# First-layer output projection regrouped from four 256-column to two 512-column weight chunks, with new slot tags for the split weights

A Trainium2 kernel in Tile, reviewed for correctness before it was run.

## The reference

~~~python
import jax, jax.numpy as jnp
from jax import lax
import numpy as np
import math
D_MODEL = 1024
BATCH = 1
SEQ = 1024
DEPTH = 1
MIX_WIDTH = D_MODEL
HEAD_DIM = 64
ATTN_WIDTH = MIX_WIDTH // 2
N_Q_HEADS = ATTN_WIDTH // HEAD_DIM
N_KV_HEADS = 2
KV_WIDTH = N_KV_HEADS * HEAD_DIM
TOK_WIDTH = MIX_WIDTH - ATTN_WIDTH
N_TOK_HEADS = TOK_WIDTH // HEAD_DIM
N_IN = ATTN_WIDTH + 2 * KV_WIDTH + 2 * TOK_WIDTH
CHUNK = 128
Q_BLOCK = 128
GRID_W = 64
ROPE_THETA = 10000.0
D_FF = 2816
CONV_W = 3
N_MOD = 6
EPS = 1e-6
def rmsnorm(x, g):
    xf = x.astype(jnp.float32)
    y = xf * lax.rsqrt(jnp.mean(xf * xf, axis=-1, keepdims=True) + EPS)
    return (y * g.astype(jnp.float32)).astype(x.dtype)
def axial_rope_tables(seq_len):
    rows = seq_len // GRID_W
    row_id = jnp.broadcast_to(jnp.arange(rows)[:, None], (rows, GRID_W)).reshape(-1).astype(jnp.float32)
    col_id = jnp.broadcast_to(jnp.arange(GRID_W)[None, :], (rows, GRID_W)).reshape(-1).astype(jnp.float32)
    axis_dim = HEAD_DIM // 2
    inv_freq = jnp.power(jnp.float32(ROPE_THETA), -jnp.arange(0, axis_dim, 2, dtype=jnp.float32) / axis_dim)
    ang_r = row_id[:, None] * inv_freq[None, :]
    ang_c = col_id[:, None] * inv_freq[None, :]
    ang = jnp.concatenate([ang_r, ang_r, ang_c, ang_c], axis=-1)
    return jnp.cos(ang), jnp.sin(ang)
def rotate_half(a):
    a1, a2 = jnp.split(a, 2, axis=-1)
    return jnp.concatenate([-a2, a1], axis=-1)
def apply_axial_rope(x, cos, sin):
    xr, xc = jnp.split(x, 2, axis=-1)
    rot = jnp.concatenate([rotate_half(xr), rotate_half(xc)], axis=-1)
    return x * cos + rot * sin
def block_attention(q, k, v):
    B, S = q.shape[0], q.shape[1]
    groups = N_Q_HEADS // N_KV_HEADS
    nb = S // Q_BLOCK
    qb = q.reshape(B, nb, Q_BLOCK, N_KV_HEADS, groups, HEAD_DIM).transpose(1, 0, 2, 3, 4, 5)
    scale = jnp.float32(HEAD_DIM ** -0.5)
    def one_block(qi):
        s = jnp.einsum('bqkgd,bskd->bkgqs', qi, k, preferred_element_type=jnp.float32) * scale
        p = jax.nn.softmax(s, axis=-1)
        return jnp.einsum('bkgqs,bskd->bqkgd', p.astype(v.dtype), v)
    ob = lax.map(one_block, qb)
    return ob.transpose(1, 0, 2, 3, 4, 5).reshape(B, S, ATTN_WIDTH)
def chunked_token_mlp(z, g_v, w_s, b_s):
    B, S = z.shape[0], z.shape[1]
    nc = S // CHUNK
    z = jax.nn.gelu(z)
    u, v = jnp.split(z, 2, axis=-1)
    v = rmsnorm(v.reshape(B, S, N_TOK_HEADS, HEAD_DIM), g_v)
    v = v.reshape(B, nc, CHUNK, N_TOK_HEADS, HEAD_DIM)
    mixed = jnp.einsum('hpq,bcqhd->bcphd', w_s, v) + b_s.T[None, None, :, :, None]
    out = u.reshape(B, nc, CHUNK, N_TOK_HEADS, HEAD_DIM) * mixed
    return out.reshape(B, S, TOK_WIDTH)
def conv_glu_ffn(h, w_up, w_conv, b_conv, w_down):
    z = h @ w_up
    zp = jnp.pad(z, ((0, 0), (1, 1), (0, 0)))
    z = zp[:, :-2] * w_conv[0] + zp[:, 1:-1] * w_conv[1] + zp[:, 2:] * w_conv[2] + b_conv
    a, b = jnp.split(z, 2, axis=-1)
    return (jax.nn.silu(a) * b) @ w_down
def first_inputs(seed: int = 0) -> dict:
    key = jax.random.key(seed)
    ks = jax.random.split(key, 24)
    f32 = jnp.float32
    L, D = DEPTH, D_MODEL
    def nrm(k, shape, scale):
        return jax.random.normal(k, shape, f32) * scale
    def gain(k, shape):
        return 1.0 + 0.05 * jax.random.normal(k, shape, f32)
    return {
        "x": nrm(ks[0], (BATCH, SEQ, D), 1.0),
        "c": nrm(ks[1], (BATCH, D), 1.0),
        "w_ada": nrm(ks[2], (L, D, N_MOD * D), 0.5 * D ** -0.5),
        "b_ada": nrm(ks[3], (L, N_MOD * D), 0.01),
        "g_norm1": gain(ks[4], (L, D)),
        "w_in": nrm(ks[5], (L, D, N_IN), D ** -0.5),
        "g_q": gain(ks[6], (L, HEAD_DIM)),
        "g_k": gain(ks[7], (L, HEAD_DIM)),
        "g_tok_v": gain(ks[8], (L, HEAD_DIM)),
        "w_s": nrm(ks[9], (L, N_TOK_HEADS, CHUNK, CHUNK), CHUNK ** -0.5),
        "b_s": 1.0 + nrm(ks[10], (L, N_TOK_HEADS, CHUNK), 0.01),
        "g_attn_out": gain(ks[11], (L, ATTN_WIDTH)),
        "g_tok_out": gain(ks[12], (L, TOK_WIDTH)),
        "w_out": nrm(ks[13], (L, MIX_WIDTH, D), MIX_WIDTH ** -0.5),
        "g_norm2": gain(ks[14], (L, D)),
        "w_up": nrm(ks[15], (L, D, 2 * D_FF), D ** -0.5),
        "w_conv": nrm(ks[16], (L, CONV_W, 2 * D_FF), CONV_W ** -0.5),
        "b_conv": nrm(ks[17], (L, 2 * D_FF), 0.01),
        "w_down": nrm(ks[18], (L, D_FF, D), D_FF ** -0.5),
        "g_final": gain(ks[19], (D,)),
    }
def first_block(x, c, w_ada, b_ada, g_norm1, w_in, g_q, g_k, g_tok_v, w_s, b_s,
              g_attn_out, g_tok_out, w_out, g_norm2, w_up, w_conv, b_conv, w_down, g_final):
    B, S, _ = x.shape
    cos, sin = axial_rope_tables(S)
    cos = cos.astype(x.dtype)[None, :, None, :]
    sin = sin.astype(x.dtype)[None, :, None, :]
    mod_all = jnp.einsum('bd,ldm->lbm', jax.nn.silu(c), w_ada) + b_ada[:, None, :]
    for l in range(DEPTH):
        sh1, sc1, gt1, sh2, sc2, gt2 = jnp.split(mod_all[l][:, None, :], N_MOD, axis=-1)
        h = rmsnorm(x, g_norm1[l]) * (1.0 + sc1) + sh1
        proj = h @ w_in[l]
        q, k, v, z = jnp.split(
            proj, [ATTN_WIDTH, ATTN_WIDTH + KV_WIDTH, ATTN_WIDTH + 2 * KV_WIDTH], axis=-1)
        q = rmsnorm(q.reshape(B, S, N_Q_HEADS, HEAD_DIM), g_q[l])
        k = rmsnorm(k.reshape(B, S, N_KV_HEADS, HEAD_DIM), g_k[l])
        q = apply_axial_rope(q, cos, sin)
        k = apply_axial_rope(k, cos, sin)
        v = v.reshape(B, S, N_KV_HEADS, HEAD_DIM)
        attn = block_attention(q, k, v)
        tok = chunked_token_mlp(z, g_tok_v[l], w_s[l], b_s[l])
        mixed = jnp.concatenate(
            [rmsnorm(attn, g_attn_out[l]), rmsnorm(tok, g_tok_out[l])], axis=-1)
        x = x + gt1 * (mixed @ w_out[l])
        h = rmsnorm(x, g_norm2[l]) * (1.0 + sc2) + sh2
        x = x + gt2 * conv_glu_ffn(h, w_up[l], w_conv[l], b_conv[l], w_down[l])
    return rmsnorm(x, g_final)
SSM_D_INNER = D_MODEL
SSM_HEAD_DIM = 64
SSM_HEADS = SSM_D_INNER // SSM_HEAD_DIM
SSM_GROUPS = 4
SSM_STATE = 128
SSM_CONV = 4
SSM_CHUNK = 128
SSM_CONV_DIM = SSM_D_INNER + 2 * SSM_GROUPS * SSM_STATE
ATT_D = D_MODEL
ATT_HEAD_DIM = 64
ATT_HEADS = ATT_D // ATT_HEAD_DIM
ATT_BLOCK = 128
RMS_EPS = 1e-6
IN_SPLITS = (SSM_D_INNER, SSM_CONV_DIM, SSM_HEADS, ATT_D, ATT_D, ATT_D, ATT_HEADS, ATT_D, D_MODEL, D_MODEL)
IN_COLS = SSM_D_INNER + SSM_CONV_DIM + SSM_HEADS + 4 * ATT_D + ATT_HEADS + 2 * D_MODEL
def _offsets(sizes):
    out, acc = [], 0
    for s in sizes[:-1]:
        acc += s
        out.append(acc)
    return out
def _rmsnorm(x, g):
    xf = x.astype(jnp.float32)
    y = xf * lax.rsqrt(jnp.mean(xf * xf, axis=-1, keepdims=True) + RMS_EPS) * g.astype(jnp.float32)
    return y.astype(x.dtype)
def _causal_dwconv(u, w, b):
    y = lax.conv_general_dilated(u, w[:, None, :].astype(u.dtype), window_strides=(1,),
                                 padding=((SSM_CONV - 1, 0),),
                                 dimension_numbers=('NWC', 'WIO', 'NWC'),
                                 feature_group_count=u.shape[-1])
    return y + b.astype(u.dtype)
def _ssd_chunked(xs, dt, a, b_mat, c_mat, d_skip):
    bsz, seqlen, n_heads, p = xs.shape
    g, n = b_mat.shape[2], b_mat.shape[3]
    r = n_heads // g
    nc = seqlen // SSM_CHUNK
    q = SSM_CHUNK
    xdt = (xs * dt[..., None]).reshape(bsz, nc, q, g, r, p)
    bc = b_mat.reshape(bsz, nc, q, g, n)
    cc = c_mat.reshape(bsz, nc, q, g, n)
    da_cs = jnp.cumsum((dt * a).reshape(bsz, nc, q, g, r), axis=2)
    causal = jnp.tril(jnp.ones((q, q), dtype=bool))
    seg = da_cs[:, :, :, None] - da_cs[:, :, None, :]
    decay = jnp.exp(jnp.where(causal[None, None, :, :, None, None], seg, -jnp.inf))
    cb = jnp.einsum('bclgn,bcsgn->bclsg', cc, bc)
    y_diag = jnp.einsum('bclsgr,bcsgrp->bclgrp', cb[..., None] * decay, xdt)
    to_end = jnp.exp(da_cs[:, :, -1:] - da_cs)
    states = jnp.einsum('bcsgn,bcsgrp->bcgrpn', bc, xdt * to_end[..., None])
    chunk_decay = jnp.exp(da_cs[:, :, -1])
    def step(carry, inp):
        st, dec = inp
        return carry * dec[..., None, None] + st, carry
    init = jnp.zeros((bsz, g, r, p, n), states.dtype)
    _, prev = lax.scan(step, init, (jnp.moveaxis(states, 1, 0), jnp.moveaxis(chunk_decay, 1, 0)))
    prev = jnp.moveaxis(prev, 0, 1)
    y_off = jnp.einsum('bclgn,bcgrpn->bclgrp', cc, prev) * jnp.exp(da_cs)[..., None]
    y = (y_diag + y_off).reshape(bsz, seqlen, n_heads, p)
    return y + xs * d_skip[:, None]
def _forgetting_attention(q, k, v, log_f):
    seqlen = q.shape[2]
    scale = ATT_HEAD_DIM ** -0.5
    fcum = jnp.cumsum(log_f, axis=-1)
    outs = []
    for blk in range(seqlen // ATT_BLOCK):
        q0, q1 = blk * ATT_BLOCK, (blk + 1) * ATT_BLOCK
        s = jnp.einsum('bhqd,bhkd->bhqk', q[:, :, q0:q1], k[:, :, :q1]).astype(jnp.float32) * scale
        s = s + fcum[:, :, q0:q1, None] - fcum[:, :, None, :q1]
        qpos = q0 + jnp.arange(ATT_BLOCK)
        kpos = jnp.arange(q1)
        s = jnp.where(kpos[None, :] <= qpos[:, None], s, -jnp.inf)
        prob = jax.nn.softmax(s, axis=-1)
        outs.append(jnp.einsum('bhqk,bhkd->bhqd', prob.astype(v.dtype), v[:, :, :q1]))
    return jnp.concatenate(outs, axis=2)
def _hybrid_layer(x, pre_g, w_in, conv_w, conv_b, dt_bias, a_log, d_skip, ssm_norm_g,
                  fgate_b, w_branch_ssm, w_branch_att, w_out, post_g):
    bsz, seqlen, _ = x.shape
    f32 = jnp.float32
    h = _rmsnorm(x, pre_g)
    proj = jnp.einsum('bld,de->ble', h, w_in)
    z_ssm, xbc, dt_raw, q, k, v, f_raw, z_att, g_ssm, g_att = jnp.split(proj, _offsets(IN_SPLITS), axis=-1)
    xbc = jax.nn.silu(_causal_dwconv(xbc, conv_w, conv_b))
    gn = SSM_GROUPS * SSM_STATE
    xs, b_ssm, c_ssm = jnp.split(xbc, [SSM_D_INNER, SSM_D_INNER + gn], axis=-1)
    dt = jax.nn.softplus(dt_raw.astype(f32) + dt_bias.astype(f32))
    a = -jnp.exp(a_log.astype(f32))
    y = _ssd_chunked(xs.astype(f32).reshape(bsz, seqlen, SSM_HEADS, SSM_HEAD_DIM), dt, a,
                     b_ssm.astype(f32).reshape(bsz, seqlen, SSM_GROUPS, SSM_STATE),
                     c_ssm.astype(f32).reshape(bsz, seqlen, SSM_GROUPS, SSM_STATE),
                     d_skip.astype(f32))
    yg = (y.reshape(bsz, seqlen, SSM_D_INNER) * jax.nn.silu(z_ssm.astype(f32)))
    yg = yg.reshape(bsz, seqlen, SSM_GROUPS, SSM_D_INNER // SSM_GROUPS)
    yg = yg * lax.rsqrt(jnp.mean(yg * yg, axis=-1, keepdims=True) + RMS_EPS)
    y_ssm = (yg.reshape(bsz, seqlen, SSM_D_INNER) * ssm_norm_g.astype(f32)).astype(x.dtype)
    def heads(t):
        return t.reshape(bsz, seqlen, ATT_HEADS, ATT_HEAD_DIM).transpose(0, 2, 1, 3)
    log_f = jax.nn.log_sigmoid(f_raw.astype(f32) + fgate_b.astype(f32)).transpose(0, 2, 1)
    o = _forgetting_attention(heads(q), heads(k), heads(v), log_f)
    o = o.transpose(0, 2, 1, 3).reshape(bsz, seqlen, ATT_D)
    y_att = (o.astype(f32) * jax.nn.silu(z_att.astype(f32))).astype(x.dtype)
    p_ssm = jnp.einsum('ble,ed->bld', y_ssm, w_branch_ssm)
    p_att = jnp.einsum('ble,ed->bld', y_att, w_branch_att)
    merged = jax.nn.sigmoid(g_ssm) * p_ssm + jax.nn.sigmoid(g_att) * p_att
    out = jnp.einsum('bld,de->ble', merged, w_out)
    return x + _rmsnorm(out, post_g)
def second_inputs(seed: int = 0) -> dict:
    key = jax.random.key(seed)
    ks = jax.random.split(key, 16)
    f32 = jnp.float32
    nl = DEPTH
    nrm = jax.random.normal
    x = nrm(ks[0], (BATCH, SEQ, D_MODEL), f32)
    pre_norm_g = 1.0 + 0.05 * nrm(ks[1], (nl, D_MODEL), f32)
    w_in = nrm(ks[2], (nl, D_MODEL, IN_COLS), f32) * D_MODEL ** -0.5
    conv_w = nrm(ks[3], (nl, SSM_CONV, SSM_CONV_DIM), f32) * SSM_CONV ** -0.5
    conv_b = 0.02 * nrm(ks[4], (nl, SSM_CONV_DIM), f32)
    dt0 = jnp.exp(jax.random.uniform(ks[5], (nl, SSM_HEADS), f32, minval=math.log(1e-3), maxval=math.log(1e-1)))
    dt_bias = dt0 + jnp.log(-jnp.expm1(-dt0))
    a_log = jnp.log(jax.random.uniform(ks[6], (nl, SSM_HEADS), f32, minval=1.0, maxval=16.0))
    d_skip = 1.0 + 0.1 * nrm(ks[7], (nl, SSM_HEADS), f32)
    ssm_norm_g = 1.0 + 0.05 * nrm(ks[8], (nl, SSM_D_INNER), f32)
    fgate_b = jax.random.uniform(ks[9], (nl, ATT_HEADS), f32, minval=1.0, maxval=4.0)
    w_branch_ssm = nrm(ks[10], (nl, SSM_D_INNER, D_MODEL), f32) * SSM_D_INNER ** -0.5
    w_branch_att = nrm(ks[11], (nl, ATT_D, D_MODEL), f32) * ATT_D ** -0.5
    w_out = nrm(ks[12], (nl, D_MODEL, D_MODEL), f32) * D_MODEL ** -0.5
    post_norm_g = 1.0 + 0.05 * nrm(ks[13], (nl, D_MODEL), f32)
    return {'x': x, 'pre_norm_g': pre_norm_g, 'w_in': w_in, 'conv_w': conv_w, 'conv_b': conv_b,
            'dt_bias': dt_bias, 'a_log': a_log, 'd_skip': d_skip, 'ssm_norm_g': ssm_norm_g,
            'fgate_b': fgate_b, 'w_branch_ssm': w_branch_ssm, 'w_branch_att': w_branch_att,
            'w_out': w_out, 'post_norm_g': post_norm_g}
def second_block(x, pre_norm_g, w_in, conv_w, conv_b, dt_bias, a_log, d_skip, ssm_norm_g,
              fgate_b, w_branch_ssm, w_branch_att, w_out, post_norm_g):
    for i in range(DEPTH):
        x = _hybrid_layer(x, pre_norm_g[i], w_in[i], conv_w[i], conv_b[i], dt_bias[i], a_log[i],
                          d_skip[i], ssm_norm_g[i], fgate_b[i], w_branch_ssm[i], w_branch_att[i],
                          w_out[i], post_norm_g[i])
    return x
def setup_inputs(seed=0):
    out = dict(first_inputs(seed))
    for name, value in second_inputs(seed + 1).items():
        if name != "x":
            out[name + "_2"] = value
    return out
def reference(
    x, c, w_ada, b_ada, g_norm1, w_in, g_q, g_k, g_tok_v, w_s, b_s, g_attn_out, g_tok_out,
    w_out, g_norm2, w_up, w_conv, b_conv, w_down, g_final, pre_norm_g_2, w_in_2, conv_w_2,
    conv_b_2, dt_bias_2, a_log_2, d_skip_2, ssm_norm_g_2, fgate_b_2, w_branch_ssm_2,
    w_branch_att_2, w_out_2, post_norm_g_2,
):
    x = first_block(
        x, c, w_ada, b_ada, g_norm1, w_in, g_q, g_k, g_tok_v, w_s, b_s, g_attn_out, g_tok_out,
        w_out, g_norm2, w_up, w_conv, b_conv, w_down, g_final,
    )
    return second_block(
        x, pre_norm_g_2, w_in_2, conv_w_2, conv_b_2, dt_bias_2, a_log_2, d_skip_2, ssm_norm_g_2,
        fgate_b_2, w_branch_ssm_2, w_branch_att_2, w_out_2, post_norm_g_2,
    )
_drawn_inputs = setup_inputs
def setup_inputs(seed=0):
    import zlib
    import numpy as np
    out = dict(_drawn_inputs(seed))
    spreads = {}
    factors = {'b_ada': 2.739,
     'g_norm1': 3.273,
     'g_q': 8.0,
     'g_k': 8.0,
     'g_tok_v': 6.277,
     'b_s': 8.0,
     'g_attn_out': 3.711,
     'g_tok_out': 4.104,
     'g_norm2': 3.174,
     'b_conv': 8.0,
     'conv_b_2': 2.815}
    for name, (base, spread) in spreads.items():
        noise = np.random.default_rng([zlib.crc32(name.encode()), seed]).standard_normal(out[name].shape)
        drawn = base * np.exp(spread * noise) if base else spread * noise
        out[name] = __import__('jax').numpy.asarray(drawn.astype(out[name].dtype))
    for name, factor in factors.items():
        out[name] = (out[name] * factor).astype(out[name].dtype)
    return out
~~~

## The kernel before

This version passed the check below.

Parts that the change does not touch are left out, as marked.

~~~python
from contextlib import ExitStack, contextmanager
import concourse.bass as bass
import concourse.tile as tile
from concourse import mybir
F32 = mybir.dt.float32
F32R = mybir.dt.float32r
BF16 = mybir.dt.bfloat16
AF = mybir.ActivationFunctionType
ALU = mybir.AluOpType
AX = mybir.AxisListType
P = 128
BIG = 1.0e30
NF = 22
class Ctx:
    def __init__(self, tc, es):
        self.tc = tc
        self.nc = tc.nc
        self.n = 0
        self.sb, self.pp = {}, {}
        self.lag, self.trail = 0, []
        self.chunk = None
        self.const = es.enter_context(tc.tile_pool(name="const", bufs=1))
# ... lines 23 to 25 left out
    def keep(self, shape, s, dt=F32):
        n = self.name(s)
        return self.const.tile(shape, dt, name=n, tag=n, bufs=1)
    @contextmanager
    def pool(self, name, side="left", **tags):
        with self.tc.tile_pool(name=name, bufs=1, side=side, reuse_waits="tile") as p:
# ... lines 32 to 37 left out
    def psum(self, name, **tags):
        with self.tc.tile_pool(name=name, bufs=1, space=bass.MemoryType.PSUM,
# ... lines 40 to 43 left out
    def t(self, tag, s, shape, dt=F32):
        p, n = self.sb[tag]
        return p.tile(list(shape), dt, name=self.name(s), tag=tag, bufs=n)
    def pg(self, s, shape=(P, 1024), dt=F32):
        return self.t("pg", s, shape, dt)
    def hp(self, s, shape=(P, 512), dt=F32):
        return self.t("hp", s, shape, dt)
    def ge(self, s, shape=(P, 512), dt=F32):
        return self.t("ge", s, shape, dt)
    def st(self, s, shape=(P, 16)):
        return self.const.tile(list(shape), F32, name=self.name(s), tag="st", bufs=24)
    def ps(self, tag, s, dt=F32, w=512):
        p, n = self.pp[tag]
        return p.tile([P, w], dt, name=self.name(s), tag=tag, bufs=n)
# ... lines 58 to 67 left out
    def after(self, ins, other):
        if other is not None:
            self.tc.add_manual_dep(ins.ins, other.ins.name, mybir.DependencyInfo(
                mybir.DependencyClass.NoSync, mybir.DependencyReason.DATA), reason="order")
    def rstd(self, ss, n, width, r=None, eps=1e-6):
        t = self.st("ms")
        r = self.st("rstd") if r is None else r
        self.nc.vector.tensor_scalar(out=t[:, :width], in0=ss, scalar1=1.0 / n, scalar2=eps,
                                     op0=ALU.mult, op1=ALU.add)
        self.nc.gpsimd.tensor_tensor(out=r[:, :width], in0=t[:, :width],
                                     in1=self.mhalf[:, :width], op=ALU.pow)
        return r[:, :width]
    def plan(self, specs):
        self.specs, self.at, self.ready = specs, 0, 0
        self.done = {}
        self.land, self.rows, self.parts = {}, {}, {}
        self.w_dma(0)
    def w_dma(self, n):
        if n >= len(self.specs) or n < self.ready or n in self.land:
            return
        _, _, width, _, *ks = self.specs[n]
        self.land[n] = []
        self.rows[n] = list(range(*(ks or (0, 8)), 1024 // width))
        for _ in range(2):
            self.w_land(n)
    def w_land(self, n):
        if not self.rows[n]:
            return
        w, c0, width, *_ = self.specs[n]
        k, per = self.rows[n].pop(0), 1024 // width
        t = self.t("wl", "land", (P, per, width))
        self.nc.sync.dma_start(t, w[k * P:(k + per) * P, c0:c0 + width]
                               .rearrange("(k p) c -> p k c", p=P))
        self.land[n].append(t)
    def w_next(self, eng=None, load=True):
        n = self.ready
        if n >= len(self.specs):
            return
        self.w_dma(n)
        _, _, width, tag, *ks = self.specs[n]
        per = 1024 // width
        k0 = ks[0] if ks else 0
        his, los = [], []
        tags = [tag] * 8 if isinstance(tag, str) else tag
        while self.land[n]:
            t, tg = self.land[n].pop(0), tags[len(his)]
            his.append(self.t(tg, "wh", (P, per, width), F32R))
            los.append(self.t(tg, "wlo", (P, per, width), F32R))
            i = self.split(his[-1], los[-1], t, eng)
            self.after(i, self.done.get(n - 2))
            self.w_land(n)
        self.land.pop(n)
        def part(k, n=n):
            self.chunk = n
            k -= k0
            return his[k // per][:, k % per, :], los[k // per][:, k % per, :]
        self.parts[n] = part
        self.ready += 1
        if load:
            self.w_dma(n + 1)
    def weights(self, ahead=True):
        n = self.at
        self.at += 1
        while self.ready <= n + ahead and self.ready < len(self.specs):
            self.w_next()
        return self.parts.pop(n)
    def mm3(self, out, lhs, rhs, first, last, **kw):
        (lh, ll), (rh, rl) = lhs, rhs
        mm = self.nc.tensor.matmul
        i = mm(out, lh, rh, start=first, stop=False, **kw)
        mm(out, lh, rl, start=False, stop=False, **kw)
        self.last = mm(out, ll, rh, start=False, stop=last, **kw)
        return i
    def act(self, s, tag="act"):
        tiles = {}
        def get(k, b):
            if (k, b) not in tiles:
                tiles[k, b] = (self.t(tag, s + "h", (P, 512), F32R),
                               self.t(tag, s + "l", (P, 512), F32R))
            return tiles[k, b]
        return get
    def gemm_tok(self, out, act, w, i):
        s = slice(i % 4 * P, i % 4 * P + P)
        for k in range(8):
            h, l = act(k, i // 4)
            self.mm3(out, (h[:, s], l[:, s]), w(k), k == 0, k == 7)
        self.done[self.chunk] = self.last
    def gemm_ch(self, out, act, w, b):
        for k in range(8):
            i = self.mm3(out, w(k), act(k, b), k == 0, k == 7)
            if k == 0 and self.lag and len(self.trail) >= self.lag:
                self.after(i, self.trail[-self.lag])
            if k % 2 and k < 7:
                yield 1.3
        self.done[self.chunk] = self.last
# ... lines 163 to 167 left out
    def scale_split(self, t, dst, scale, bias=None, how="dve"):
        nc = self.nc
        h, l = dst
        if how == "dve" and bias is None:
            nc.scalar.activation(h, t, AF.Copy, scale=scale)
            nc.vector.scalar_tensor_tensor(out=l, in0=t, scalar=scale, in1=h.bitcast(F32),
# ... lines 174 to 183 left out
        nc.scalar.copy(h, f)
        eng = nc.gpsimd if how == "pool" else nc.vector
        eng.tensor_tensor(out=l, in0=f, in1=h.bitcast(F32), op=ALU.subtract)
    def sumsq(self, src, acc):
        junk = self.hp("junk", (P, 1024), BF16)
        n = src.shape[-1]
        self.nc.scalar.activation(junk[:, :n], src, AF.Square, accum_out=acc)
# ... lines 191 to 199 left out
    def to_act(self, xn, dst, b, scale, bias=None, tag="T"):
        for k in range(8):
            self.transpose_half([x(k) for x in xn], dst(k, b),
                                scale[:, k:k + 1], None if bias is None else bias[:, k:k + 1],
                                tag, "act" if k % 2 and bias is not None else "dve")
            yield 0.44
    def bcast_row(self, dst, row):
        self.nc.sync.dma_start(dst, row.unsqueeze(0).to_broadcast([P, row.shape[0]]))
def interleave(main, *others):
    gens = [[g, t, 0.0] for g, t in others]
    done = 0.0
    for dt in main[0]:
        done += dt
        for g in gens:
            while g[0] is not None and g[2] / g[1] < done / main[1]:
                try:
                    g[2] += next(g[0])
                except StopIteration:
                    g[0] = None
    for g in gens:
        if g[0] is not None:
            drain(g[0])
def drain(gen):
    for _ in gen:
        pass
# ... lines 225 to 236 left out
def load_columns(cx, I):
# ... lines 238 to 249 left out
    cx.col = {}
    for gi, grp in enumerate(groups):
        rows = cx.ge("rows", (P, P))
        r = 0
        spans = []
        for nm, ap in grp:
            n = ap.shape[0] // P
            nc.scalar.dma_start(rows[r:r + n, :], ap.rearrange("(r p) -> r p", p=P))
            spans.append((nm, r, n))
            r += n
        t = cx.ps("T", "colT")
# ... lines 261 to 266 left out
def first_layer(cx, I, specs, x4_scr):
# ... lines 268 to 282 left out
    def ada(runs, eng):
        n = len(runs)
        acc.append(cx.hp("acc", (P, n, 512)))
        for k in range(8):
            wt = cx.ge("wada", (P, n, 512))
            for j, c in enumerate(runs):
                nc.sync.dma_start(wt[:, j], w_ada[k * P:(k + 1) * P, c:c + 512])
            if k == 0:
# ... lines 291 to 305 left out
    def ada_cols(a, c0, out, gain=None):
        t = ada_total(a).rearrange("p (j q) -> p q j", q=4)
        for q in range(4):
            r = slice(32 * q, 32 * q + 32)
            tt(out=out[r], in0=t[r, q], in1=b_ada[r, c0 // P:c0 // P + 4], op=ALU.add)
        if gain is not None:
# ... lines 312 to 324 left out
    def load_x(b):
        for i in range(4 * b, 4 * b + 4):
            t = cx.pg("x")
            nc.sync.dma_start(t, x[i * P:(i + 1) * P, :])
            xt.append(t)
    def norm_x(b):
        for i in range(4 * b, 4 * b + 4):
# ... lines 332 to 427 left out
    def later(n, fn, *args):
        pend.append([n, fn, args])
    def tick():
        for p in list(pend):
            p[0] -= 1
# ... lines 433 to 435 left out
    def flush():
        while pend:
            tick()
    def tok_half(w, act, b, begun=None):
        o = cx.ps("S", "tok", w=1024) if begun is None else begun
        for j in range(4):
# ... lines 442 to 546 left out
    def v_half(cc, w, b):
# ... lines 548 to 556 left out
        for v in vv:
# ... lines 558 to 566 left out
            nc.scalar.copy(vh, v)
            vl = cx.hp("vl", (P, 2, 256), F32R)
            tt(out=vl, in0=v, in1=vh.bitcast(F32), op=ALU.subtract)
            vs.append((vh, vl))
        return vs
    def u_half(cc, w, b):
        o = yield from tok_half(w, hT, b)
        zu[cc, b] = cx.pg("zu", (P, 4, 256))
        nc.scalar.activation(zu[cc, b].rearrange("p a d -> p (a d)"), o, AF.Gelu_apprx_tanh)
    def mix(cc, b, vs, h):
        wh, wl = (w[:, h * P:(h + 1) * P] for w in w_sT[cc])
        s = slice(h * 64, h * 64 + 64)
        o = cx.ps("V", "mix")[:, :256]
        for e, (vh, vl) in enumerate(vs):
            cx.mm3(o[:, e * 128:e * 128 + 128], (wh, wl), (vh[:, :, s], vl[:, :, s]), True,
                   True)
        u = zu[cc, b][:, :, s]
# ... lines 584 to 586 left out
    def z_pair(cc):
        wv, wu = cx.weights(False), cx.weights(False)
        load_ws(cc)
        for b in range(2):
# ... lines 591 to 594 left out
        if cc == 0:
            cx.w_next()
    def modulation(cols):
        for c in cols:
            yield from ada((c,), nc.vector)
            a = acc.pop()[:, 0]
            r = slice(4 * (c // 512 % 2), 4 * (c // 512 % 2) + 4)
            if c // 1024 == 3:
                later(4, ada_cols, a, c, sh2[:, r])
            elif c // 1024 == 4:
                later(4, ada_cols, a, c, a2[:, r], cx.col["g_norm2"][:, r])
            else:
                row = int(c > 4096)
                if c % 1024 == 0:
                    gates.append(cx.pg("gate"))
                later(4, ada_row, a, c, gates[row][:, c % 1024:c % 1024 + 512])
    def first_half():
        w_q = cx.weights(False)
        norm_x(1)
        tables()
        yield from kv_half(w_kv, 0)
        n = 0
        for dt in q_half(0, w_q, 0):
# ... lines 618 to 622 left out
            yield dt
        drain(columns)
        yield from kv_half(w_kv, 1)
        yield from q_half(0, w_q, 1)
    drain(first_half())
    def q_last():
        w = cx.weights(False)
        for b in range(2):
            yield from q_half(1, w, b)
    mT = cx.act("mix")
    steps = [(hf, c, pr, j) for hf in range(2) for c in range(2) for pr in range(2)
             for j in range(4)]
    st, run = {}, {}
    def scores(n, e):
# ... lines 637 to 642 left out
        o = hf * 512 + j * P
        qs = slice(o, o + P)
        S = cx.ps("S", "S", w=1024)
        for half in range(2):
            s = slice(half * 512, half * 512 + 512)
            i = nc.tensor.matmul(S[:, s], q_st[h][:, qs], kk[c][:, s], start=True, stop=False)
            if half == 0:
                cx.after(i, run.get("end"))
            nc.tensor.matmul(S[:, s], q_st[h][:, qs], kk["lo", c][:, s], start=False, stop=True)
        nm = cx.st("nm")
        nc.vector.tensor_reduce(out=nm[:, 0:1], in_=S, axis=AX.X, op=ALU.max, negate=True)
        pt = cx.pg("prob")
        nc.scalar.activation(pt, S, AF.Exp, bias=nm[:, 0:1], accum_out=st[n]["rs"][:, e:e + 1])
        st[n]["p"].append(pt)
    def attention():
        pair, acc_o, parts = {}, {}, {}
# ... lines 659 to 670 left out
        def pv(n, kp):
            c = steps[n][1]
            if n % 2 == 0 and kp == 0:
                acc_o[0] = cx.ps("V", "o")
            o = acc_o[0][:, n % 2 * 256:n % 2 * 256 + 256]
# ... lines 676 to 686 left out
        def done(n, o):
            hf, c, pr, j = steps[n]
            if j % 2 == 0:
                pair.update(oT=cx.hp("oT", (P, 256)), rinv=cx.st("rinv"))
            rv = pair["rinv"][:, :4].rearrange("p (a h) -> p a h", h=2)
            nc.vector.reciprocal(rv[:, j % 2], st[n]["rs"][:, :2])
            lo = cx.hp("olo", (P, 256))
            nc.scalar.copy(lo[:64], o[64:])
            for e in range(2):
                q = slice(e * P, e * P + P)
                tt(out=pair["oT"][e * 64:e * 64 + 64, j % 2 * P:j % 2 * P + P], in0=o[:64, q],
                   in1=lo[:64, q], op=ALU.add)
            st.pop(n)
            if j % 2 == 1:
                later(2, head_pair, hf, c, pr, j // 2, dict(pair), rv)
            tick()
        def values(n):
            run["last"] = run["tr"]
            for kp in range(4):
                pv(n, kp)
        for n in range(len(steps)):
# ... lines 708 to 710 left out
            for kp in range(4):
                tr(n, kp)
                if kp == 1 and n > 0:
                    values(n - 1)
                    yield 1.7
# ... lines 716 to 718 left out
    def head_pair(hf, c, pr, sub, pair, rv):
        t = cx.ps("T", "oTT")
        for j in range(2):
            nc.tensor.transpose(t[:, j * P:(j + 1) * P], pair["oT"][:, j * P:(j + 1) * P],
                                cx.ident)
        if pr == 0 and sub == 0:
            at[c, hf] = cx.pg("at", (P, 4, 256))
        dst = at[c, hf][:, 2 * sub:2 * sub + 2, pr * 128:pr * 128 + 128]
# ... lines 727 to 729 left out
    def out_norm(parts, b, k0, gain):
        s = cx.st("oss")
        junk = cx.hp("junk", (P, 1024), BF16)
        for c in range(2):
            for j in range(4):
# ... lines 735 to 738 left out
        r = cx.rstd(s[:, :4], 512.0, 4)
        for c in range(2):
            v = parts[c, b]
            nc.gpsimd.tensor_tensor(out=v, in0=v, in1=r.unsqueeze(2).to_broadcast([P, 4, 256]),
                                    op=ALU.mult)
            yield 0.5
        yield 5
        for k in range(4):
            v = parts[k // 2, b]
            e = slice(k % 2 * P, k % 2 * P + P)
            cx.transpose_half([v[:, j, e] for j in range(4)], mT(k0 + k, b),
                              gain[:, k:k + 1], how="pool")
            yield 1
    def side():
        for b in range(2):
            yield from out_norm(zu, b, 4, cx.col["g_tok_out"])
        cx.w_next()
        while at_done[0] < 17:
            yield 1.0
        yield from out_norm(at, 0, 0, cx.col["g_attn_out"])
        while at_done[0] < 26:
            yield 1.0
        load_x2(0)
    at_done = [0]
    def counted():
        for dt in attention():
            at_done[0] += dt < 1
            yield dt
    x2 = []
    def load_x2(b):
        for i in range(4 * b, 4 * b + 4):
            t = cx.pg("x2")
            nc.sync.dma_start(t, x[i * P:(i + 1) * P, :])
            x2.append(t)
    mods = (2048, 2560, 3072, 3584, 4096, 4608, 5120, 5632)
    interleave((chain(q_last(), z_pair(0), z_pair(1)), 106.0), (modulation(mods[:0]), 20.0))
    flush()
    for j in range(2):
        scores(0, j)
    interleave((counted(), 172.0), (side(), 70.0), (modulation(mods[0:4]), 30.0))
    flush()
    h2T = cx.act("h2")
    gt1 = gates[0]
    load_x2(1)
    def out_half(n, w, b):
        s = slice(n * 256, n * 256 + 256)
        o = yield from tok_half(w, mT, b)
        for j in range(4):
            i = 4 * b + j
            f = cx.hp("og", (P, 256))
            tt(out=f, in0=o[:, j * 256:j * 256 + 256], in1=gt1[:, s], op=ALU.mult)
            nc.gpsimd.tensor_tensor(out=x2[i][:, s], in0=f, in1=x2[i][:, s], op=ALU.add)
    xn = {}
    def norm2(b):
        xn[b] = [cx.pg("xn") for _ in range(4)]
        for j in range(4):
            cx.norm_tile(x2[4 * b + j], xn[b][j])
    def out_first():
        for b in range(2):
            for n in range(2):
                if b == 0:
                    ws.append(cx.weights(False))
                yield from out_half(n, ws[n], b)
                if b == 0 and n == 0:
                    cx.w_next()
                if b == 1:
                    cx.w_next()
    ws = []
    tail = out_norm(at, 1, 0, cx.col["g_attn_out"])
    interleave((out_first(), 42.0), (tail, 31.0), (modulation(mods[4:8]), 20.0))
    ws = [cx.weights(False), cx.weights(False)]
    for n in range(2):
        drain(out_half(2 + n, ws[n], 0))
    norm2(0)
    h_first = cx.to_act([cx.cols(t) for t in xn[0]], h2T, 0, a2, sh2)
    def out_last():
        for n in range(2):
            yield from out_half(2 + n, ws[n], 1)
            if n == 0:
                cx.w_next()
                cx.w_next()
    interleave((out_last(), 21.0), (delayed(h_first, 8.0), 12.0),
               (modulation(mods[8:]), 10.0))
    flush()
    norm2(1)
    GRP = 2
    w_down = I["w_down"][0]
    wc = [cx.col["w_conv0"], cx.col["w_conv1"], cx.col["w_conv2"]]
    bc = cx.col["b_conv"]
    gt2 = gates[1]
    def down_w(m):
        hi = cx.pg("wdh", dt=F32R)
        lo = []
        for j in range(2):
            s = slice(j * 512, j * 512 + 512)
            f = cx.ge("wdf")
            nc.sync.dma_start(f, w_down[m * P:(m + 1) * P, s])
            nc.gpsimd.tensor_tensor(out=f, in0=f, in1=gt2[:, s], op=ALU.mult)
            lo.append(cx.hp("wdl", dt=F32R))
            cx.split(hi[:, s], lo[j], f)
        return hi, lo
    def down(gs, dws, rows=range(8), after=None):
        for i in rows:
            r = slice(i * P, i * P + P)
            for j in range(2):
                if j and len(gs) > GRP:
                    yield 1.3
                s = slice(j * 512, j * 512 + 512)
                o = cx.ps("T", "dn")
                for e, ((gh, gl), (wh, wl)) in enumerate(zip(gs, dws)):
                    cx.mm3(o, (gh[:, r], gl[:, r]), (wh[:, s], wl[j]), e == 0,
                           e == len(gs) - 1)
                tt(out=x2[i][:, s], in0=o, in1=x2[i][:, s], op=ALU.add)
            if after is not None:
                after(i)
            yield 2.6
    def up_tile(m, part):
        w = cx.weights(m > 0)
        c = m + NF * part
        S = cx.ps("S", "up", w=1024)
        for b in range(2):
            yield from cx.gemm_ch(S[:, b * 512:b * 512 + 512], h2T, w, b)
            yield 1.3
        y = cx.pg("y")
        nc.scalar.activation(y, S, AF.Identity, scale=wc[1][:, c:c + 1], bias=bc[:, c:c + 1])
        stt(out=y[:, 1:], in0=S[:, :1023], scalar=wc[0][:, c:c + 1], in1=y[:, 1:],
            op0=ALU.mult, op1=ALU.add)
# ... lines 866 to 875 left out
    for m in range(NF):
        ups = [up_tile(m, part) for part in range(2)]
        if m == 0:
            for u in ups:
                drain(half(u))
            drain(cx.to_act([cx.cols(t) for t in xn[1]], h2T, 1, a2, sh2))
        ya = run(ups[0])
        if m == 0:
            cx.w_next()
        nc.scalar.activation(ya, ya, AF.Silu)
        if pend_down is not None and m < NF - GRP:
            drain(down(*pend_down))
            pend_down = None
        yb = run(ups[1])
        if m == 0:
            cx.w_next()
        tt(out=ya, in0=ya, in1=yb, op=ALU.mult)
        gs.append((cx.pg("gh", dt=F32R), cx.pg("gl", dt=F32R)))
        cx.split(*gs[-1], ya)
        dws.append(down_w(m))
        if len(gs) == GRP and m < NF - 1:
            pend_down, gs, dws = (gs, dws), [], []
    gf = cx.pg("g_final")
# ... lines 899 to 903 left out
    def finish(i):
        s1 = cx.st("ssf")
        t = x2[i] if i < 7 else cx.pg("t")
        cx.sumsq(x2[i], s1[:, 0:1])
        (nc.gpsimd if i % 4 < 3 else nc.vector).tensor_tensor(out=t, in0=x2[i], in1=gf,
                                                             op=ALU.mult)
        nc.sync.dma_start(x4_scr[i * P:(i + 1) * P, :], t)
# ... lines 911 to 916 left out
        if i == 7:
            parts = [x2[i]]
        elif i == 6:
            parts = [cx.pg("xn")]
        else:
            parts = [cx.t("act" if i < 4 else "ge", "xn", (P, 512)) for _ in range(2)]
        xn.append(cx.cols(*parts))
        tt(out=s1[:, 3:4], in0=r, in1=r2, op=ALU.mult)
        n = 1024 // len(parts)
        for e, o in enumerate(parts):
            v = t[:, e * n:e * n + n]
            if i % 4 < 3:
# ... lines 929 to 936 left out
    for i in range(4):
        drain(tile_done(i))
    conv = first_tokens()
    for n, dt in enumerate(chain(*(tile_done(i) for i in range(4, 8)))):
        for _ in range((n >= 2) + (n >= 6)):
            next(conv, None)
    drain(conv)
    psum.close()
    return h3T, cx.to_act(xn[4:], h3T, 1, pre, tag="S")
Z_SSM, XS, BM, CM, DT = 0, 1024, 2048, 2560, 3072
QO, KO, VO, FO, ZA, GS, GA = 3088, 4112, 5136, 6160, 6176, 7200, 8224
def second_tasks():
    tasks = []
    for g in range(4):
        tasks += [("x0", XS + g * 256, g), ("x1", XS + g * 256 + P, g), ("B", BM + g * P, g),
                  ("C", CM + g * P, g), ("z0", Z_SSM + g * 256, g),
                  ("z1", Z_SSM + g * 256 + P, g)]
    gates = [("gate", c0 + m * P, (gi, m)) for gi, c0 in enumerate((GS, GA)) for m in range(8)]
    for p in range(8):
        tasks += gates[2 * p - 2 + (p > 5):2 * p + (p > 4) + (p > 5)] if p else []
# ... lines 957 to 961 left out
def second_layer(cx, I, hT, late, scr, out):
# ... lines 963 to 966 left out
    x4_scr = scr["x4"]
    halves = [slice(0, 512), slice(512, 1024)]
    psum = ExitStack()
    psum.enter_context(cx.psum("ps2", S=3, T=2, V=1, G=2))
# ... lines 971 to 985 left out
    def steps():
# ... lines 987 to 997 left out
        for b in range(2):
            o = cx.ps("G", "dt")
            for k in range(8):
                h, l = hT(k, b)
                for both in ((True, False) if k == 0 else (False, True)):
                    if both:
                        nc.tensor.matmul(o[:112], whl[:, k], h, start=k == 0, stop=k == 7,
                                         skip_group_check=True)
                    else:
                        nc.tensor.matmul(o[:48], whl[:, k, :48], l, start=False, stop=False,
                                         skip_group_check=True)
                if k % 2:
# ... lines 1010 to 1019 left out
        tv = t[:, :384].rearrange("p (c w) -> p w c", w=48)
        y = cx.hp("dty", (P, 32, 8))
        bb = bias2.unsqueeze(2)
        tt(out=y[:, :16], in0=tv[:, 0:16], in1=bb[:, :16].to_broadcast([P, 16, 8]), op=ALU.add)
        stt(out=y[:, 16:], in0=tv[:, 32:48], scalar=-1.0,
            in1=bb[:, 16:].to_broadcast([P, 16, 8]), op0=ALU.mult, op1=ALU.subtract)
        yield 3
        u, s = cx.hp("dtu", (P, 32, 8)), cx.hp("dts", (P, 32, 8))
        s2, pl = cx.hp("dts2", (P, 32, 8)), cx.hp("dtp", (P, 32, 8))
        stt(out=u, in0=y, scalar=-1.0, in1=y, op0=ALU.mult, op1=ALU.max)
        nc.scalar.activation(u, u, AF.Exp, scale=-1.0)
# ... lines 1031 to 1076 left out
    def conv_body(g, nm, ci):
        def body(w):
# ... lines 1079 to 1092 left out
            G = Gs[g]
# ... lines 1094 to 1124 left out
    def zs_body(g, e):
        def body(w):
            G = Gs[g]
# ... lines 1128 to 1137 left out
    def ssd(g):
        G = Gs[g]
# ... lines 1140 to 1195 left out
        def products(c, seg, xd, ce, carry):
# ... lines 1197 to 1201 left out
            Y = Ys[c // 4]
# ... lines 1203 to 1333 left out
    def attention():
# ... lines 1335 to 1341 left out
        def scores(p, i, e):
            A = As[p]
            q, kk, kl, fc = A["q"][e], A["kk"][e], A["kl"][e], fcs[e]
            qs = slice(i * P, i * P + P)
            W = (i + 1) * P
# ... lines 1347 to 1351 left out
            for n0 in reversed(range(0, W, 512)):
                n1 = min(W, n0 + 512)
                S = cx.ps("S", "S")
# ... lines 1355 to 1389 left out
        def pv(p, i, kp):
            A = As[p]
# ... lines 1392 to 1408 left out
        def gated(p, blocks):
            A = As[p]
# ... lines 1411 to 1430 left out
        for job in next_jobs(0):
            scores(*job)
            yield 0.107 * (job[1] + 1)
        for n, (p, blocks) in enumerate(units):
            if n + 1 < len(units):
                if units[n + 1][0] != p:
# ... lines 1437 to 1486 left out
    todo = [(kind, what) for kind, _, what in second_tasks()] + [("ssm", m) for m in range(8)]
    ends = {(kind, what): n + 1 for n, (kind, what) in enumerate(todo)}
    marks = [ends["z1", g] for g in range(4)] + [ends["za", p] for p in range(8)] + [len(todo)]
    done = [2]
    def until(mark):
        post, last = iter(()), None
        while done[0] < mark:
            kind, what = todo[done[0]]
            if kind == "ssm" and what == 0:
                yield from split_T(ysT, 0)
            second = kind == "v" and what[1][0] > 0
            w = None if second else cx.weights(False)
            body = make[kind](what)(w)
            if kind == "v" and not second:
                cx.w_next()
            yield from half(body)
            if kind != "v" or second:
                cx.w_next()
            if last not in ("x1", "B"):
                yield from post
            if kind == "ssm" and what == 0:
                yield from split_T(ysT, 1)
            yield from half(body)
# ... lines 1510 to 1515 left out
    dts = steps()
    ws = [cx.weights(False), cx.weights(False)]
    first = [make["x%d" % e](0)(ws[e]) for e in range(2)]
    next(dts)
    for g in first:
        drain(half(g))
    for _ in range(4):
        next(late)
    drain(half(dts))
    drain(late)
    for g in first:
        drain(half(g))
        cx.w_next()
    drain(half(dts))
    next(first[0], 0)
    cx.lag = 0
    interleave((until(marks[0]), 43.0), (chain(delayed(first[1], 1.0), dts), 32.0))
    att = attention()
    for n in range(12):
# ... lines 1535 to 1541 left out
        span = 15.0 if n < 4 else (4 + (n == 11) - (n == 4)) * 6.3
        interleave((main, span), (rest, 10.5 * (marks[n + 1] - done[0])))
        if n < 4:
            Gs[n].clear()
    load_T(yaT, scr["ya"], 0, [7])
    load_T(yaT, scr["ya"], 1)
    mT = cx.act("merged")
    def branch(m, w, b):
        t1, t2 = cx.ge("t1"), cx.ge("t2")
        nc.sync.dma_start(t1, scr["t1"][m * P:(m + 1) * P, halves[b]])
        nc.sync.dma_start(t2, scr["g1"][m * P:(m + 1) * P, halves[b]])
        o = cx.ps("G", "br")
        drain(cx.gemm_ch(o, yaT, w, b))
        tt(out=t2, in0=o, in1=t2, op=ALU.mult)
        tt(out=t2, in0=t1, in1=t2, op=ALU.add)
        cx.split(*mT(m, b), t2)
    ws = [cx.weights(False), cx.weights(False)]
    drain(split_T(yaT, 0, [6, 7]))
    for m in range(2):
        branch(m, ws[m], 0)
    drain(split_T(yaT, 1))
    for m in range(2):
        branch(m, ws[m], 1)
        cx.w_next()
    for m in range(2, 8):
        w = cx.weights()
        for b in range(2):
            branch(m, w, b)
# ... lines 1570 to 1574 left out
    def residual(i):
        res[i] = [cx.ge("x4") for _ in halves]
        for x, h in zip(res[i], halves):
            nc.sync.dma_start(x, x4_scr[i * P:(i + 1) * P, h])
            nc.scalar.activation(x, x, AF.Copy, scale=cx.rfin[:, i:i + 1])
    for n, s in enumerate(halves):
        w = cx.weights()
        if n == 1:
            residual(0)
        for i in range(8):
            if n == 1 and i < 7:
                residual(i + 1)
            o = cx.ps("GSGSS"[i % 5], "out2")
            cx.gemm_tok(o, mT, w, i)
            cx.sumsq(o, sso[:, 2 * i + n:2 * i + n + 1])
            tt(out=os_[i][:, s], in0=o, in1=pgain[:, s], op=ALU.mult)
# ... lines 1591 to 1596 left out
                    stt(out=os_[i][:, h], in0=os_[i][:, h], scalar=r, in1=x,
                        op0=ALU.mult, op1=ALU.add)
                    nc.sync.dma_start(out[i * P:(i + 1) * P, h], os_[i][:, h])
    psum.close()
_INS = ["x", "c", "w_ada", "b_ada", "g_norm1", "w_in", "g_q", "g_k", "g_tok_v", "w_s", "b_s",
        "g_attn_out", "g_tok_out", "w_out", "g_norm2", "w_up", "w_conv", "b_conv", "w_down",
        "g_final", "pre_norm_g_2", "w_in_2", "conv_w_2", "conv_b_2", "dt_bias_2", "a_log_2",
        "d_skip_2", "ssm_norm_g_2", "fgate_b_2", "w_branch_ssm_2", "w_branch_att_2", "w_out_2",
        "post_norm_g_2"]
def shape_constants():
    import numpy as np
    tri = np.triu(np.ones((P, P), np.float32))
    neg_s = np.where(tri > 0, np.float32(0), np.float32(-BIG))
    quads = np.kron(np.ones((4, 4), np.float32), np.eye(32, dtype=np.float32))
    consts = np.concatenate([np.eye(P, dtype=np.float32), tri, neg_s, -neg_s.T, quads], axis=1)
    pos = np.arange(1024)
    inv = np.power(np.float32(10000.0), -np.arange(0, 32, 2, dtype=np.float32) / np.float32(32))
    ar = (pos // 64).astype(np.float32)[:, None] * inv[None, :]
    ac = (pos % 64).astype(np.float32)[:, None] * inv[None, :]
    cos = np.cos(np.concatenate([ar, ar, ac, ac], axis=-1))
    sin = np.sin(np.concatenate([-ar, ar, -ac, ac], axis=-1))
    return {"consts": np.ascontiguousarray(consts),
            "rope": np.concatenate([cos, sin], axis=1).astype(np.float32)}
def setup(cx, I):
    nc = cx.nc
    k = cx.keep([P, 640], "consts")
    nc.scalar.dma_start(k, I["consts"])
    cx.ident, cx.tri = k[:, 0:128], k[:, 128:256]
    cx.neg_s, cx.pos_q, cx.quads = k[:, 256:384], k[:, 384:512], k[:, 512:640]
    cx.identr = cx.keep([P, P], "identr", F32R)
    nc.vector.tensor_copy(cx.identr, cx.ident)
    cx.ones = cx.keep([P, P], "ones")
    nc.vector.memset(cx.ones, 1.0)
    cx.mhalf = cx.keep([P, 16], "mhalf")
    nc.vector.memset(cx.mhalf, -0.5)
def scratch(nc):
    d = lambda n, s: nc.dram_tensor(n, s, F32, kind="Internal").ap()
    return {"x4": d("scr_x4", (1024, 1024)), "da": d("scr_da", (P, P)), "fc": d("scr_fc", (P, P)),
            "xs": d("scr_xs", (1024, 1024)), "ys": d("scr_ys", (1024, 1024)), "ya": d("scr_ya", (1024, 1024)),
            "t1": d("scr_t1", (1024, 1024)),
            "g0": d("scr_g0", (1024, 1024)), "g1": d("scr_g1", (1024, 1024))}
def weight_order(cx, I):
    w_in, w_in2 = I["w_in"][0], I["w_in_2"][0]
    cols = [512, 0, 256, 1280, 768, 1536, 1024]
    order = [(w_in, c, 256, "pg" if n % 2 else "wp") for n, c in enumerate(cols)]
    order += [(I["w_out"][0], c, 256, "pg" if c % 512 else "wp") for c in range(0, 1024, 256)]
    order += [(I["w_up"][0], (m + NF * part) * P, P, "wp") for m in range(NF)
              for part in range(2)]
    order += [(w_in2, c, 256, "wp", *what[1]) if kind == "v" else (w_in2, c, P, "wp")
              for kind, c, what in second_tasks()]
    order += [(I[n][0], m * P, P, "wp") for n in ("w_branch_ssm_2", "w_branch_att_2")
              for m in range(8)]
    return order + [(I["w_out_2"][0], c, 512, ["pg"] * (4 if c else 2) + ["wp"] * 2)
                    for c in (0, 512)]
def both_layers(tc, I, out):
    with ExitStack() as es:
        cx = Ctx(tc, es)
        scr = scratch(cx.nc)
        with cx.pool("all", act=32, wl=2, wp=4, pg=21, hp=9, ge=5):
            h3T, late = first_layer(cx, I, weight_order(cx, I), scr["x4"])
            second_layer(cx, I, h3T, late, scr, out[0])
def kernel(**inputs):
    import numpy as _np
    import concourse.bacc as _bacc
    import concourse.tile as _tile
    from concourse import mybir as _mybir
    from concourse.bass_utils import run_bass_kernel_spmd as _run
    nc = _bacc.Bacc("TRN2", target_bir_lowering=False, num_devices=1)
    arrays, args = {}, {}
    given = {name: _np.ascontiguousarray(inputs[name]) for name in _INS}
    given.update(shape_constants())
    for name, a in given.items():
        arrays[f"in_{name}_dram"] = a
        args[name] = nc.dram_tensor(f"in_{name}_dram", a.shape, _mybir.dt.from_np(a.dtype),
                                    kind="ExternalInput").ap()
    out = nc.dram_tensor("out_0_dram", (1, 1024, 1024), _mybir.dt.float32,
                         kind="ExternalOutput").ap()
    with _tile.TileContext(nc) as tc:
        both_layers(tc, args, out)
    r = _run(nc, [arrays], core_ids=[0])
    return r.results[0]["out_0_dram"]
~~~

## The change

The output projection of the first layer is to run with 512-column moving operands, so that each activation block is loaded as stationary operand half as often. `weight_order` now lists `w_out` as two 512-wide chunks. `w_next` accepts a pair of tags per part, so that high and low halves can lie in slots of different tags. `out_half` computes two token blocks per two-bank PSUM tile, and `out_first` and `out_last` are re-paced to match.

~~~diff
--- before.py
+++ after.py
@@ -110,10 +110,11 @@
         his, los = [], []
         tags = [tag] * 8 if isinstance(tag, str) else tag
         while self.land[n]:
             t, tg = self.land[n].pop(0), tags[len(his)]
-            his.append(self.t(tg, "wh", (P, per, width), F32R))
-            los.append(self.t(tg, "wlo", (P, per, width), F32R))
+            th, tl = (tg, tg) if isinstance(tg, str) else tg
+            his.append(self.t(th, "wh", (P, per, width), F32R))
+            los.append(self.t(tl, "wlo", (P, per, width), F32R))
             i = self.split(his[-1], los[-1], t, eng)
             self.after(i, self.done.get(n - 2))
             self.w_land(n)
         self.land.pop(n)
@@ -780,44 +781,42 @@
     h2T = cx.act("h2")
     gt1 = gates[0]
     load_x2(1)
     def out_half(n, w, b):
-        s = slice(n * 256, n * 256 + 256)
-        o = yield from tok_half(w, mT, b)
-        for j in range(4):
-            i = 4 * b + j
-            f = cx.hp("og", (P, 256))
-            tt(out=f, in0=o[:, j * 256:j * 256 + 256], in1=gt1[:, s], op=ALU.mult)
-            nc.gpsimd.tensor_tensor(out=x2[i][:, s], in0=f, in1=x2[i][:, s], op=ALU.add)
+        s = slice(n * 512, n * 512 + 512)
+        for i0 in (4 * b, 4 * b + 2):
+            o = cx.ps("S", "tok", w=1024)
+            for j in range(2):
+                cx.gemm_tok(o[:, j * 512:j * 512 + 512], mT, w, i0 + j)
+                tick()
+                yield 5.4
+            for j in range(2):
+                f = cx.hp("og")
+                tt(out=f, in0=o[:, j * 512:j * 512 + 512], in1=gt1[:, s], op=ALU.mult)
+                nc.gpsimd.tensor_tensor(out=x2[i0 + j][:, s], in0=f, in1=x2[i0 + j][:, s],
+                                        op=ALU.add)
     xn = {}
     def norm2(b):
         xn[b] = [cx.pg("xn") for _ in range(4)]
         for j in range(4):
             cx.norm_tile(x2[4 * b + j], xn[b][j])
     def out_first():
-        for b in range(2):
-            for n in range(2):
-                if b == 0:
-                    ws.append(cx.weights(False))
-                yield from out_half(n, ws[n], b)
-                if b == 0 and n == 0:
-                    cx.w_next()
-                if b == 1:
-                    cx.w_next()
-    ws = []
+        w = cx.weights(False)
+        yield from out_half(0, w, 0)
+        cx.w_next()
+        yield from out_half(0, w, 1)
     tail = out_norm(at, 1, 0, cx.col["g_attn_out"])
-    interleave((out_first(), 42.0), (tail, 31.0), (modulation(mods[4:8]), 20.0))
-    ws = [cx.weights(False), cx.weights(False)]
-    for n in range(2):
-        drain(out_half(2 + n, ws[n], 0))
+    interleave((out_first(), 43.0), (tail, 31.0), (modulation(mods[4:8]), 20.0))
+    w_o = cx.weights(False)
+    drain(out_half(1, w_o, 0))
     norm2(0)
     h_first = cx.to_act([cx.cols(t) for t in xn[0]], h2T, 0, a2, sh2)
     def out_last():
-        for n in range(2):
-            yield from out_half(2 + n, ws[n], 1)
-            if n == 0:
+        for n, dt in enumerate(out_half(1, w_o, 1)):
+            if n == 1:
                 cx.w_next()
                 cx.w_next()
+            yield dt
     interleave((out_last(), 21.0), (delayed(h_first, 8.0), 12.0),
                (modulation(mods[8:]), 10.0))
     flush()
     norm2(1)
@@ -1638,9 +1637,10 @@
 def weight_order(cx, I):
     w_in, w_in2 = I["w_in"][0], I["w_in_2"][0]
     cols = [512, 0, 256, 1280, 768, 1536, 1024]
     order = [(w_in, c, 256, "pg" if n % 2 else "wp") for n, c in enumerate(cols)]
-    order += [(I["w_out"][0], c, 256, "pg" if c % 512 else "wp") for c in range(0, 1024, 256)]
+    order += [(I["w_out"][0], 0, 512, ["wp"] * 2 + ["pg"] * 2),
+              (I["w_out"][0], 512, 512, ["pg"] * 3 + [("pg", "wp")])]
     order += [(I["w_up"][0], (m + NF * part) * P, P, "wp") for m in range(NF)
               for part in range(2)]
     order += [(w_in2, c, 256, "wp", *what[1]) if kind == "v" else (w_in2, c, P, "wp")
               for kind, c, what in second_tasks()]
~~~

## The check

The check is the build for the chip, then a run in the instruction-level simulator with its race detector on. The run must end, and the outputs must be finite and agree with the reference within bounds. The ways it can end:

A. it passes
B. a data race: two accesses to the same memory (SBUF, PSUM or DRAM) that nothing orders, a PSUM bank conflict among them
C. a semaphore race: a wait that different increments can meet, or an increment or clear that is not ordered with a wait and can change what the wait sees
D. deadlock or hang: instructions wait on each other for ever, whether the build finds the cycle, the simulator stops, or the run times out
E. NaN or inf turns up in an output or on the way
F. wrong values: finite, but they differ from the reference by more than the check allows
G. a read of memory that was never written or still holds another tile's data, or an access out of bounds
H. the build refuses the kernel: no space, an operand or instruction that the hardware rules do not allow, or a check of the builder such as low-precision accumulation
I. the chip stops the program with an error

## The review, before the run

**Slots of tag "pg" during attention (least trusted).** A 512-wide chunk has `per = 2`, so it has four parts and needs eight 4 KiB slots.

- Chunk 7 was entirely "wp". It is now `["wp"] * 2 + ["pg"] * 2`, which is four "pg" slots.
- It is still prepared by the `cx.w_next()` in `side()`, after both `out_norm(zu, ...)` calls. That is mid-attention, and its matmuls run only after attention.

The pool has `pg=21`. Counting what attention holds:

- `q_st[h][:, qs]` spans 1024 columns for 8 heads. `hT` fills all 32 act slots while these are built, and act, hp and ge slots are only 512 wide. "pg" is the only plausible home: 8 slots.
- `kk[c]` and `kk["lo", c]`, also 1024 wide: 4 slots.
- The stacked V for two KV heads is 2048 floats per partition, probably 2 more. Its allocation is not shown.
- `gates[0]`: 1 slot. `at[c, hf]`: two in the first half. `at[0, 1]` is first written near step 19, before `out_norm(at, 0, ...)` has been emitted far enough to release the old pair: 3 slots.

Without V this gives 12 + 4 + 1 + 3 = 20, which leaves one slot for `pt = cx.pg("prob")`. With V it gives 22, which leaves none. The old version had 16 to 18 here and three or more slots for probabilities.

Each step needs both heads' probabilities before its transposes and values finish. Tiles of one tag are first written in code order, so later probabilities also queue behind chunk 7's "pg" tiles. The transposes that would free `at[., 0]` use "T" PSUM tiles, probably queued behind the attention transposes. Q, K and V are freed only as attention advances. That closes a slot cycle.

The guard `while at_done[0] < 26` before `load_x2(0)` supports the view that "pg" is tight until the first KV group's queries die.

**"pg" after attention.** x2 8, gates 2, chunk 7 4, `at[., 1]` 2 and chunk 8 7 make 23. The two `at` tiles are released by `tail`, which needs no visible "pg" tile, so 21 fits. Later, x2 8 + gates 2 + chunk 8 7 + `xn[0]` 4 is again 21. Safe.

**"wp".** Chunk 8's last low half waits for chunk 7, and `out_half(0, w, 1)` needs no "wp", so there is no cycle. The second `w_next` in `out_last` wants a fifth slot, which chunk 8 frees when its own matmuls end. This is a stall only.

**Order of `mT(k, 1)`.** `act.get` creates a missing tile, so `tail` must be emitted before the first `gemm_tok` with b = 1. At that point main is at 21.6/43 and `tail` has been driven to 15.57 units. The visible yields before its last transpose sum to 9, plus hidden square-sum yields. The old pacing also stood near one half. Probably safe.

**`a2` and the pending list.** There are now four ticks per half. The `drain(out_half(1, w_o, 0))` supplies four, enough for `later(4, ada_cols, ...)` before `h_first` starts. Accumulators stay longer in hp, at most about four of nine slots.

**PSUM.** `o[:, j * 512:j * 512 + 512]` is exactly one bank per group. The Trainium skill's PSUM page limits a matmul output to one bank and clears written-bits per bank. Each group has its own bank and its own start, so this is safe. Tile orders evacuation against reuse.

**Indices and numerics.** `w(k)` yields `[:, k % 2, :]`, 512 wide. `i0 + j` covers four rows per b, and the `gt1` and `x2` slices match. The sums have the same terms, and `("pg", "wp")` unpacks correctly.

**Semaphores and races.** There are no manual semaphores, and the NoSync edges only guide order.

Chances: A 0.24, B 0.01, C 0.01, D 0.66, E 0.01, F 0.02, G 0.03, H 0.02, I 0.00.

Forecast: D

## The result

The version deadlocked.

~~~text
DeadlockException: Deadlock detected!
Tile S_755_3796 (needed by I-3797, InstMatmult from kernel.py::649) is waiting for a slot of tag 'S' of pool 'ps1' (bufs=2); all of that tag's slots are held by S_734_3726, S_752_3787.
Tile prob_736_3733 (needed by I-3734, InstActivation from kernel.py::656) is waiting for a slot of tag 'pg' of pool 'all' (bufs=21); all of that tag's slots are held by at_457_2815, at_639_3429, gate_525_3046, kk_133_503, kk_135_506, kl_134_504, kl_136_507, prob_733_3724, q_st_145_557, q_st_146_558, q_st_147_559, q_st_148_560, q_st_234_1105, q_st_235_1106, q_st_236_1107, q_st_237_1108, vst_137_509, wh_719_3687, wh_721_3691, wlo_720_3688, wlo_722_3692.
Tile land_1135_5174 (needed by I-5175, InstDMACopy from kernel.py::99) is waiting for a slot of tag 'wl' of pool 'all' (bufs=2); all of that tag's slots are held by land_723_3695, land_724_3697.
If the tiles on a line above must be live at the same time, raise bufs= for their tag or give some of them another tag.
  line 1674, in kernel: with _tile.TileContext(nc) as tc:
~~~

## The repair

A later version passed the same check. Against the failing version:

~~~diff
--- before.py
+++ after.py
@@ -74,48 +74,51 @@
         r = self.st("rstd") if r is None else r
         self.nc.vector.tensor_scalar(out=t[:, :width], in0=ss, scalar1=1.0 / n, scalar2=eps,
                                      op0=ALU.mult, op1=ALU.add)
         self.nc.gpsimd.tensor_tensor(out=r[:, :width], in0=t[:, :width],
                                      in1=self.mhalf[:, :width], op=ALU.pow)
         return r[:, :width]
     def plan(self, specs):
         self.specs, self.at, self.ready = specs, 0, 0
         self.done = {}
-        self.land, self.rows, self.parts = {}, {}, {}
+        self.land, self.rows, self.parts, self.begun = {}, {}, {}, {}
         self.w_dma(0)
     def w_dma(self, n):
         if n >= len(self.specs) or n < self.ready or n in self.land:
             return
         _, _, width, _, *ks = self.specs[n]
         self.land[n] = []
         self.rows[n] = list(range(*(ks or (0, 8)), 1024 // width))
         for _ in range(2):
             self.w_land(n)
     def w_land(self, n):
         if not self.rows[n]:
             return
         w, c0, width, *_ = self.specs[n]
         k, per = self.rows[n].pop(0), 1024 // width
         t = self.t("wl", "land", (P, per, width))
         self.nc.sync.dma_start(t, w[k * P:(k + per) * P, c0:c0 + width]
                                .rearrange("(k p) c -> p k c", p=P))
         self.land[n].append(t)
-    def w_next(self, eng=None, load=True):
+    def w_next(self, eng=None, load=True, part=None):
         n = self.ready
         if n >= len(self.specs):
             return
         self.w_dma(n)
         _, _, width, tag, *ks = self.specs[n]
         per = 1024 // width
         k0 = ks[0] if ks else 0
-        his, los = [], []
+        his, los = self.begun.pop(n, ([], []))
         tags = [tag] * 8 if isinstance(tag, str) else tag
         while self.land[n]:
+            if len(his) == part:
+                self.begun[n] = his, los
+                return
             t, tg = self.land[n].pop(0), tags[len(his)]
             th, tl = (tg, tg) if isinstance(tg, str) else tg
             his.append(self.t(th, "wh", (P, per, width), F32R))
             los.append(self.t(tl, "wlo", (P, per, width), F32R))
             i = self.split(his[-1], los[-1], t, eng)
             self.after(i, self.done.get(n - 2))
             self.w_land(n)
         self.land.pop(n)
         def part(k, n=n):
@@ -747,19 +750,19 @@
         for k in range(4):
             v = parts[k // 2, b]
             e = slice(k % 2 * P, k % 2 * P + P)
             cx.transpose_half([v[:, j, e] for j in range(4)], mT(k0 + k, b),
                               gain[:, k:k + 1], how="pool")
             yield 1
     def side():
         for b in range(2):
             yield from out_norm(zu, b, 4, cx.col["g_tok_out"])
-        cx.w_next()
+        cx.w_next(part=2)
         while at_done[0] < 17:
             yield 1.0
         yield from out_norm(at, 0, 0, cx.col["g_attn_out"])
         while at_done[0] < 26:
             yield 1.0
         load_x2(0)
     at_done = [0]
     def counted():
         for dt in attention():
~~~

## Which parts matter

Each of these was run through the same check:

- only the part of the repair at lines 83 to 83 (from `self.land, self.rows, self.parts = {}, {}, {}`) of the failing version: deadlocked, as before
- only the part of the repair at lines 102 to 102 (from `def w_next(self, eng=None, load=True):`) of the failing version: deadlocked, as before
- the repair without its part at lines 110 to 113 (from `his, los = [], []`) of the failing version: deadlocked, as before
- the repair without its part at lines 756 to 756 (from `cx.w_next()`) of the failing version: deadlocked, as before

## Why

**The fault.** The new chunk list gives the first half of `w_out` the tags `["wp"] * 2 + ["pg"] * 2`. Its width is 512, so `per = 2`, and the eight row blocks make four parts with a high and a low tile each. Parts 0 and 1 fill the four "wp" slots. Parts 2 and 3 take four "pg" slots. Before the change this chunk had two parts, both in "wp", and took no "pg" slot.

The whole chunk is still split by `cx.w_next()` in `side()`, while attention is running. Its only readers are the `gemm_tok` calls of `out_first`. These come after attention in code order and read `mT`, half of which (k 0 to 3) is made from attention's output.

**The arithmetic.** The message lists what holds the 21 "pg" slots:

- 8 `q_st`
- 2 `kk` and 2 `kl`
- 1 `vst`
- 2 `at`
- 1 `gate`
- 4 tiles of the new chunk (`wh_719`, `wlo_720`, `wh_721`, `wlo_722`)
- 1 `prob_733`

Without the probability that is 20, which leaves one slot for `pt = cx.pg("prob")`. Without the four weight tiles it would be 16, leaving five.

**The order.** In code order the weight tiles (3687 to 3692) come first, then `prob_733_3724`, then `prob_736_3733`. By the ids, between the last two stand the activation that writes `prob_733` and then one score up to its own activation: its tile `S_734_3726`, four matmuls, the `nm` tile and a reduction. So the readers of `prob_733` come after I-3734.

- `prob_736` is the waiter, and no holder can leave before it is written.
- The weight tiles wait for the output projection, which follows attention.
- The queries serve both values of `hf`, so all eight are still in use.
- `prob_733` waits for its readers, which the names suggest are the transposes of its step in `tr`. Why these cannot all run before `prob_736` exists lies in lines left out, probably in `tr` or its order edges.

The other two lines of the message follow from this. `S_734` is read by the blocked activation I-3734. `S_752` is read by a later activation whose probability queues behind `prob_736`, so `S_755` finds both "S" slots held. `land_1135` finds both "wl" slots held by `land_723` and `land_724`. These were created right after the weight tiles, which fits the next chunk's first two parts from `self.w_dma(n + 1)`; they wait for a split that comes after attention.

**The repair.** `cx.w_next(part=2)` splits only the two "wp" parts during attention. The test `if len(his) == part:` then stores them in `self.begun` and returns before `self.ready += 1`. Parts 2 and 3 stay in the two "wl" slots. When `out_first` calls `cx.weights(False)`, `self.ready` still names this chunk, so `w_next` resumes from `self.begun.pop(n, ([], []))`. The four "pg" tiles are then first written after attention's tiles in code order.

This is a cure. No slot is added and no tile changes tag; the claim moves to a point where attention no longer depends on it.

All four places work as one repair. Lines 83 and 102 are plumbing, and each alone still deadlocks. Leaving out the early return (110 to 113) makes `part` ignored, and leaving out the call (756) makes it unused; both deadlock. Leaving out only 83 or only 102 was not run; by the code each would be a Python error. The rewritten `out_half`, `out_first` and `out_last` are unchanged by the repair and passed with it, as did the paired tag `("pg", "wp")`.

Which loop step stopped is not settled by the message.

## On a chip

The build stops on the slot cycle, so no program reaches a chip. If the same slots and write order were imposed as waits, ScalarE would wait for ever for a slot that only later work frees, so this is more than a checker's objection; that rests on the code and the tool message, with no chip run shown.

## The review in hindsight

The forecast was D, and the deciding step was right: counting chunk 7's parts as "four "pg" slots", noting that `side()` splits them in mid-attention while their readers come after it, and adding up the other holders of the 21 slots.

The itemised sum was off in two places, both too high. V was guessed as "probably 2 more"; it holds one slot, and its allocation is left out above. `at` was counted as three, because `at[0, 1]` was assumed to be live at the critical moment. The message holds only two `at` tiles. The visible order in `side()` points the same way: `cx.w_next()` stands before the wait `while at_done[0] < 17`, which suggests that the squeeze begins before any second-half `at` tile is needed. With V the review had 22, where the message shows 20 besides `prob_733`. Its figure of 20 without V equals the real total because the missing V slot and the extra `at` tile cancel.

The remark about transposes for `at[., 0]` queuing on "T" was not needed. The message names no "T" tile; the second probability of an adjacent pair was already stuck.

The "pg" counts after attention, the "wp" argument and the `mT(k, 1)` ordering are not contradicted by the repaired version, which keeps the rewritten projection code and passes; a pass does not confirm each count.

## What to carry to other kernels

When a chunk is made wider or its tags change, recount the shared tag at the point where the tiles are first written, and keep them in the count until their last reader in code order. A prefetch issued inside a phase but read only after it takes slots from that phase for all the rest of it. If the remaining slots do not cover what one step needs live at once, the build can deadlock. Moving only the part of the prefetch that uses the contended tag past the phase was enough here, with no slot added.
